# A change to a kernel

A Trainium2 kernel in raw Bass. Each change is traced through the code before it is run; then its result is given, and at the end why.

## The inputs

From the reference program:

~~~python
D_MODEL = 1024
BATCH = 1
SEQ = 512
DEPTH = 1
N_Q_HEADS = 16
N_KV_HEADS = 2
HEAD_DIM = 64
Q_GROUP = N_Q_HEADS // N_KV_HEADS
WINDOW = 128
BLOCK = 128
ATTN_W = N_Q_HEADS * HEAD_DIM
KV_W = N_KV_HEADS * HEAD_DIM
N_BUCKETS = 32
MAX_DISTANCE = 128
LRU_W = D_MODEL
LRU_BLOCKS = 8
LRU_BW = LRU_W // LRU_BLOCKS
CONV_W = 4
LRU_C = 8.0
N_EXPERTS = 16
N_GROUPS = 4
EXPERTS_PER_GROUP = N_EXPERTS // N_GROUPS
TOP_K = 2
EXPERT_FF = 512
ALPHA = (2 * DEPTH) ** 0.25
BETA = (8 * DEPTH) ** -0.25
LN_EPS = 1e-5
IN_SPLITS = (ATTN_W, KV_W, KV_W, LRU_W, LRU_W, D_MODEL, D_MODEL)
IN_W = sum(IN_SPLITS)
kernel_name = "hybrid_swa_rglru_grouped_moe_deepnorm_adaln"
~~~

The reference program's inputs, by name, type and shape:

~~~text
x: float32 [1, 512, 1024]
c: float32 [1, 1024]
ada_w: float32 [1, 1024, 6144]
ada_b: float32 [1, 6144]
w_in: float32 [1, 1024, 5376]
attn_sink: float32 [1, 16]
rel_bias: float32 [32, 16]
conv_w: float32 [1, 4, 1024]
conv_b: float32 [1, 1024]
lru_wa: float32 [1, 8, 128, 128]
lru_ba: float32 [1, 1024]
lru_wx: float32 [1, 8, 128, 128]
lru_bx: float32 [1, 1024]
lru_lambda: float32 [1, 1024]
w_out: float32 [1, 1024, 1024]
ln1_g: float32 [1, 1024]
ln1_b: float32 [1, 1024]
router_w: float32 [1024, 16]
router_b: float32 [16]
moe_w_gate: float32 [1, 16, 1024, 512]
moe_w_up: float32 [1, 16, 1024, 512]
moe_w_down: float32 [1, 16, 512, 1024]
ln2_g: float32 [1, 1024]
ln2_b: float32 [1, 1024]
~~~

## The kernel

This version passes the check below. Parts that the changes do not touch are left out, as marked.

~~~python
import math
from contextlib import ExitStack
import numpy as np
import concourse.bass as bass
from concourse import mybir
ALU = mybir.AluOpType
ACT = mybir.ActivationFunctionType
AX = mybir.AxisListType
F32 = mybir.dt.float32
F32R = mybir.dt.float32r
I32 = mybir.dt.int32
U32 = mybir.dt.uint32
P = 128
D = 1024
KT = D // P
T = 512
NT = T // P
# ... lines 18 to 20 left out
NE, GRP, EPG = 16, 4, 4
FF = 512
FT = FF // P
ALPHA = 2 ** 0.25
# ... lines 25 to 29 left out
TILES = ([("k", 0, COL_K), ("v", 0, COL_V)]
# ... lines 31 to 35 left out
NPROJ = len(TILES)
# ... lines 37 to 39 left out
NU = 16
START = [13 + (3 * n) // 2 for n in range(NU)]
UNIT_AT = {s: n for n, s in enumerate(START)}
NA2 = 16
A2_BUFS = 3
A2_AT = [2 + (11 * n) // NA2 for n in range(NA2)]
SUB = 32
NOVER = 31
# ... lines 48 to 54 stand in the diff
    c = np.zeros((P, C_END + 64 + 2 * P), np.float32)
    c[:, C_ID:C_ID + P] = np.eye(P)
    c[:, C_LOW:C_LOW + P] = np.triu(np.ones((P, P)), 1)
    dist = np.arange(383) - 127
    exact = NBUCKET // 2
    d = np.maximum(dist, 0)
# ... lines 61 to 63 left out
    for j in range(383):
        if 0 <= dist[j] < WIN:
            c[bucket[j], C_HOT + j] = 1.0
        else:
            c[NBUCKET, C_HOT + j] = MASKED
    c[NBUCKET, C_HOT + 383] = MASKED
    c[:, C_TOK:C_TOK + NT] = np.arange(P)[:, None] + P * np.arange(NT)[None]
    c[:, C_EXP:C_EXP + NE] = np.arange(NE)
# ... lines 72 to 77 stand in the diff
    c[:, C_ROW:C_ROW + P] = np.arange(P) % SUB
    return c
def hybrid_layer(nc, x, c, ada_w, ada_b, w_in, attn_sink, rel_bias, conv_w, conv_b, lru_wa, lru_ba,
                 lru_wx, lru_bx, lru_lambda, w_out, ln1_g, ln1_b, router_w, router_b, moe_w_gate,
# ... lines 82 to 89 left out
    with ctx:
# ... lines 91 to 97 left out
        def at(offset, name, shape, dt=F32):
            size = 4 * int(np.prod(shape[1:]))
            assert offset + size <= 229344, name
            return nc.alloc_sbuf_tensor_at(name, shape, dt, offset=offset), offset + size
        KB = 1024
        R_S = region(5 * KB + 768)
        R_A = region(16 * KB)
        R_B = region(16 * KB)
        R_W = region(36 * KB)
        R_Q = region(16 * KB)
        R_U = region(32 * KB)
        R_Y = region(16 * KB)
        R_Z = region(32 * KB)
        R_T = region(38 * KB)
        def small(name, shape, dt=F32):
            t, end = at(small.at, name, shape, dt)
            small.at = (end + 31) // 32 * 32
            assert small.at <= R_A
            return t
        small.at = R_S
        cst = small("cst", [P, C_END])
        ident = cst[:, C_ID:C_ID + P]
        ones = small("ones", [P, P])
# ... lines 121 to 125 left out
        cact = small("cact", [P, KT])
# ... lines 127 to 133 left out
        stats = small("stats", [P, 2, 6])
        aggr = small("aggr", [P, NT, 2])
        rstd = small("rstd", [P, NT])
# ... lines 137 to 141 left out
        x_sb, _ = at(R_A, "x_sb", [P, NT, D])
        uT, _ = at(R_B, "uT", [P, KT, T])
        uh, _ = at(R_U, "uh", [P, KT, T], F32R)
        ul, _ = at(R_U + 16 * KB, "ul", [P, KT, T], F32R)
        wax, _ = at(R_Q + 8 * KB, "wax", [P, 2, KT, P])
        assert R_U == R_Q + 16 * KB and R_Y == R_U + 32 * KB
        ada1, _ = at(R_Q, "ada1", [P, 8, 2 * D])
# ... lines 149 to 151 left out
        q_sb, _ = at(R_Q, "q_sb", [P, KT, T])
        yb, _ = at(R_Y, "yb", [P, KT, T])
        ix, _ = at(R_A, "ix", [P, KT, T])
        dec, _ = at(R_B, "dec", [P, KT, T])
        yh, _ = at(R_A, "yh", [P, KT, T], F32R)
        yl, _ = at(R_B, "yl", [P, KT, T], F32R)
# ... lines 158 to 196 left out
        flip, o = at(o, "flip", [P, P])
        assert o <= R_T + 8 * KB
# ... lines 199 to 204 stand in the diff
            t_, o = at(R_Z + 8 * KB * k, f"woh{k}", [P, D], F32R)
# ... lines 206 to 222 stand in the diff
        lg_ = route("lg_", [P, NT, NE])
        sc = route("sc", [P, NT, NE])
# ... lines 225 to 255 left out
        for i, o_ in enumerate((R_U, R_Z, R_B)):
# ... lines 257 to 269 left out
        ysb = []
        for i in range(2):
# ... lines 272 to 277 stand in the diff
        fin = [[at(R_U + 12 * KB * i + 4 * KB * j, f"fin{i}{j}", [P, D])[0] for j in range(3)] for i in range(NT)]
        psum = ctx.enter_context(nc.psum_tensor("psum", [P, 8, 512], F32))
        bank = [psum[:, i, :] for i in range(8)]
        scores = psum[:, 2:4, :].rearrange("p a (b s) -> p a b s", b=2)
        ptps = psum[:, 4:6, :].rearrange("p a (b h q) -> p a b h q", b=2, h=2)
        XB = (1, 2, 3, 5)
        def sem(name):
            return ctx.enter_context(nc.semaphore(name))
        const_in, param_in, small_in = (sem(n) for n in ("const_in", "param_in", "small_in"))
        x_in = [sem(f"x_in{c}") for c in range(2)]
        ada1_sem = [sem(f"ada1_in{j}") for j in range(8)]
        ada2_sem = [sem(f"ada2_in{j}") for j in range(A2_BUFS)]
        raw_in = [sem(f"raw_in{i}") for i in range(3)]
        gu_in = [[sem(f"gu_in{i}_{half}") for half in range(2)] for i in range(NSLOTS)]
        dn_in = [sem(f"dn_in{i}") for i in range(NSLOTS)]
        gath = [sem(f"gath{i}") for i in range(2)]
        iota_in = sem("iota_in")
        bias_dma, bias_in0, bias_in1, flip_in = sem("bias_dma"), sem("bias_in0"), sem("bias_in1"), sem("flip_in")
# ... lines 296 to 301 stand in the diff
        fgather = [sem(f"fgather{i}") for i in range(NT)]
        names = """setup_done pcol_ps bvec_ps xT_ps u_even u_odd mod1_ps mod1_sb u_hi u_lo split_hi split_lo proj_ps evac
# ... lines 304 to 313 stand in the diff
        ada_v = ada_w[0].rearrange("(p j) n -> p j n", j=8)
        wg_v = moe_w_gate[0].rearrange("e (k p) f -> e p k f", p=P)
# ... lines 316 to 319 left out
        def load_gate_up(sp, e, slot, half):
            ks = slice(4 * half, 4 * half + 4)
            for m, v in enumerate((wg_v, wu_v)):
                sp.dma_start(wgu[slot][m][:, ks, :], v[e][:, ks, :]).then_inc(gu_in[slot][half], 16)
# ... lines 324 to 328 left out
        def _(sp):
            for j in range(8):
                sp.dma_start(ada1[:, j, :], ada_v[:, j, 0:2 * D]).then_inc(ada1_sem[j], 16)
# ... lines 332 to 334 left out
            def load_tile(t):
                if t >= 3:
                    sp.wait_ge(S["split_lo"], t - 2)
# ... lines 338 to 357 left out
            sp.dma_start(wax[:, 1, :, :], lru_wx[0].rearrange("h i j -> i h j")).then_inc(lruw_in, 16)
            for t in range(3, NPROJ + KT):
# ... lines 360 to 365 stand in the diff
                if t == START[12] - 1:
                    load_bias(3)
                if t == 17:
                    for h in range(2):
# ... lines 370 to 402 stand in the diff
            sp.wait_ge(S["ctrl_done"], 1)
            sp.wait_ge(S["idx_ps"], 1)
            sp.dma_start(g2r[:, :], ln2_g[0].partition_broadcast(P)).then_inc(rows_in, 16)
            sp.dma_start(be2r[:, :], ln2_b[0].partition_broadcast(P)).then_inc(rows_in, 16)
            def refill(e, slot, last):
# ... lines 408 to 410 left out
                sp.wait_ge(S["d_ps"], last + 1)
# ... lines 412 to 418 left out
            for t in range(NT):
                sp.wait_ge(S["fin_out"], t + 1)
# ... lines 421 to 423 left out
        def _(pool):
            pool.dma_start(rbs[0:NBUCKET, :], rel_bias).then_inc(S["pool_in"], 16)
            pool.dma_start(sinkt[:, :], attn_sink[0].partition_broadcast(P)).then_inc(S["pool_in"], 16)
            pool.wait_ge(S["u_lo"], 1)
            pool.dma_start(flip[:, :], consts[:, C_FLIP:C_FLIP + P]).then_inc(flip_in, 16)
            for n in range(NA2):
                j, half = n // 2, n % 2
                if n == A2_BUFS:
# ... lines 432 to 440 stand in the diff
                pool.dma_start(ada2[n % A2_BUFS][:, :], ada_v[:, j, (2 + 2 * half) * D:(4 + 2 * half) * D])\
                    .then_inc(ada2_sem[n % A2_BUFS], 16)
            pool.wait_ge(S["ada2_used"], NA2)
            pool.memset(zrow[:, :], 0.0).then_inc(S["z_done"], 1)
            pool.wait_ge(S["z_done"], 1)
            for n in range(7):
# ... lines 447 to 457 stand in the diff
            def gather(par):
                pool.indirect_dma_start(xring[par][:, :], None, u2_g,
                                        bass.IndirectOffsetOnAxis(ap=idn[par][:, 0:1], axis=0)).then_inc(gath[par], 16)
            for par in range(2):
                pool.tensor_copy(idn[par][:, :], idx[:, par:par + 1]).then_inc(S["idn_done"], 1)
                pool.wait_ge(S["idn_done"], par + 1)
                gather(par)
            pool.wait_ge(S["ctrl_done"], 1)
            nblk = pool.value_load(ctrl[0:1, NUM:NUM + 1], min_val=NE, max_val=NBLK)
            with pool.Fori(0, nblk + 1, 2) as b:
                for par in range(2):
# ... lines 469 to 472 left out
                    pool.tensor_copy(idn[par][:, :], idx[:, bass.ds(b + (par + 2), 1)]).then_inc(S["idn_done"], 1)
                    pool.wait_ge(S["xgs_rdy"], b + (par + 1))
                    pool.wait_ge(S["idn_done"], b + (par + 3))
                    pool.sem_inc(S["pool_went"], 1)
                    gather(par)
            for q in y_st:
                pool.wait_ge(q, ((nblk + 1) // 2) * 16 + 16)
            pool.sem_inc(S["pool_went"], 1)
            pool.wait_ge(S["x1_done"], NT)
# ... lines 482 to 486 left out
        def _(act):
            A = act.activation
            act.dma_start(ccol[:, :], c[0].rearrange("(p j) -> p j", j=8)).then_inc(small_in, 16)
            act.dma_start(cst[:, :], consts[:, 0:C_END]).then_inc(const_in, 16)
# ... lines 491 to 503 left out
            A(pcol[:, :], bank[7][:, 0:64], ACT.Copy).then_inc(S["pcol_sb"], 1)
# ... lines 505 to 507 left out
            A(bvec[:, :], psum[0:16, 6, 0:384], ACT.Copy).then_inc(S["bvec_sb"], 1)
            def split(t):
                act.wait_ge(raw_in[t % 3], 16 * (t // 3 + 1))
                if t < NPROJ:
                    if t >= 3:
                        act.wait_ge(S["proj_ps"], t - 2)
                        act.wait_ge(S["split_lo"], t - 2)
                    A(whi[t % 3][:, :, :], raw[t % 3][:, :].rearrange("p (k n) -> p k n", k=KT), ACT.Copy)\
                        .then_inc(S["split_hi"], 1)
                else:
                    k = t - NPROJ
                    act.wait_ge(mod2_out, 16 * 8)
                    act.wait_ge(S["y_zero"], 16 * 8)
                    if k >= 4:
                        act.wait_ge(S["o_ps"], NU)
                        act.wait_ge(S["gelu_done"], KT)
                    A(woh[k][:, :], raw[t % 3][:, :], ACT.Copy).then_inc(S["split_hi"], 1)
            act.wait_ge(S["mod1_sb"], 2)
            for k in range(KT):
                bias_, scale_ = mod1[:, k:k + 1], mod1[:, 8 + k:9 + k]
                if k % 2 == 1:
                    act.wait_ge(S["u_odd"], k // 2 + 1)
                    A(uh[:, k, :], uT[:, k, :], ACT.Copy).then_inc(S["u_hi"], 1)
# ... lines 531 to 537 left out
            def evacuate(s):
                kind, i, _ = TILES[s]
# ... lines 540 to 551 left out
                elif kind == "lg":
# ... lines 553 to 555 left out
                    A(xg[i % 2][:, :], b, ACT.Copy).then_inc(S["evac"], 1)
                elif kind == "gb":
# ... lines 558 to 560 left out
                    A(gt[i % 2][:, :], b, ACT.Tanh, scale=0.5).then_inc(S["evac"], 1)
                else:
# ... lines 563 to 565 left out
                    A(gt[i % 2][:, :], b, ACT.Tanh, scale=0.5).then_inc(S["evac"], 1)
            for s in range(NPROJ + 2):
# ... lines 568 to 570 left out
                if n is not None:
# ... lines 572 to 574 left out
                    if n % 4 == 0:
                        A(ptb[:, :, :, 0, :], ptps[:, :, :, 0, :], ACT.Copy).then_inc(S["pt_sb"], 1)
                    else:
                        A(ptb[:, :, :, :, :], ptps[:, :, :, :, :], ACT.Copy).then_inc(S["pt_sb"], 1)
# ... lines 579 to 585 left out
                if 0 <= i < KT:
# ... lines 587 to 589 left out
                    A(yb[:, i, :], dec[:, i, :], ACT.Tanh, scale=k8[:, i:i + 1]).then_inc(S["t_done"], 1)
                if s == 13:
                    act.wait_ge(S["t_done"], KT)
# ... lines 593 to 597 left out
                if s in (6, 8):
                    h = 1 if s == 6 else 0
                    act.wait_ge(S["v_ps"], 5 - h)
                    A(kk[h][:, :], bank[4 + h], ACT.Copy).then_inc(S["v_sb"], 1)
                if s == 6:
                    act.wait_ge(S["v_ps"], 3)
                    A(vv[:, :, :], bank[4].rearrange("p (t n) -> p t n", t=NT), ACT.Copy).then_inc(S["v_sb"], 1)
                if s == 4:
                    act.wait_ge(S["v_ps"], 1)
                    A(kk[0][:, :], bank[4], ACT.Copy).then_inc(S["v_sb"], 1)
                    act.wait_ge(S["v_ps"], 2)
                    A(tt[0][:, :], bank[5], ACT.Copy).then_inc(S["v_sb"], 1)
                n = UNIT_AT.get(s - 4)
                if n is not None:
                    hg, blk_ = n // 4, n % 4
                    act.wait_ge(S["o_ps"], n + 1)
                    A(q_sb[:, 2 * hg:2 * hg + 2, blk_ * P:(blk_ + 1) * P],
                      bank[6][:, 0:256].rearrange("p (i q) -> p i q", i=2), ACT.Copy).then_inc(S["ya_done"], 1)
# ... lines 616 to 630 left out
                if 0 <= i < KT:
                    act.wait_ge(S["y_done"], i + 1)
                    A(yh[:, i, :], q_sb[:, i, :], ACT.Copy).then_inc(S["y_hi"], 1)
# ... lines 634 to 654 stand in the diff
            for q in y_st:
                act.sem_inc(q, 16)
            act.wait_ge(S["rt_exp"], 1)
            A(tiny[:, 0, :], tiny[:, 0, :], ACT.Silu).then_inc(S["rt_exp"], 1)
            def gated(b):
                act.wait_ge(S["gu_ps"], b + 1)
                A(hsil[64:128, :], psum[0:64, 0, 0:256], ACT.Silu).then_inc(S["silu_done"], 1)
# ... lines 662 to 665 left out
            def y_out(b, par, stored):
                act.wait_ge(S["d_ps"], b + 1)
                act.wait_ge(y_st[par], stored)
                A(ysb[par][:, :], bank[3][:, 0:256], ACT.Copy).then_inc(S["y_ev"], 1)
                act.wait_ge(S["y_ev"], b + 2)
# ... lines 671 to 678 left out
            nblk = act.value_load(ctrl[0:1, NUM:NUM + 1], min_val=NE, max_val=NBLK)
# ... lines 680 to 688 left out
            def weigh(t):
                act.wait_ge(fgather[t], 32)
                A(fin[t][1][:, :], fin[t][1][:, :], ACT.Copy, scale=wA[:, t:t + 1]).then_inc(S["fin_a"], 1)
            def moments(t):
                z, spare = fin[t][0][:, :], fin[t][1][:, :]
                act.wait_ge(S["fin_z"], t + 1)
                A(spare, z, ACT.Copy, accum_out=fsum[:, t, 0:1]).then_inc(S["fin_s"], 1)
                act.wait_ge(S["fin_s"], 3 * t + 1)
                A(fsum[:, t, 1:2], fsum[:, t, 0:1], ACT.Copy, scale=-1.0 / D).then_inc(S["fin_s"], 1)
# ... lines 698 to 700 left out
                A(rstd[:, t:t + 1], fsum[:, t, 2:3], ACT.Sqrt, bias=epst[:, 0:1], scale=1.0 / D).then_inc(S["fin_sqrt"], 1)
# ... lines 702 to 707 left out
        def _(dve):
            V = nc.vector
            n_order = [0]
            def mark(ins):
                n_order[0] += 1
                ins.then_inc(S["dve_order"], 1)
                return n_order[0]
            def chain(ins):
                dve.wait_ge(S["dve_order"], mark(ins))
# ... lines 717 to 722 stand in the diff
            chain(V.tensor_scalar(tiny[:, 2, :], lam, -1.0, None, ALU.mult))
            chain(V.tensor_tensor(tiny[:, 1, :], tiny[:, 2, :], lam, ALU.min))
# ... lines 725 to 727 left out
            V.tensor_tensor(cact[:, :], ccol[:, :], tiny[:, 0, :], ALU.mult).then_inc(S["c_done"], 1)
            dve.wait_ge(S["c_done"], 1)
            def split(t):
                dve.wait_ge(S["split_hi"], t + 1)
                if t < NPROJ:
                    r3 = raw[t % 3][:, :].rearrange("p (k n) -> p k n", k=KT)
                    V.tensor_tensor(wlo[t % 3][:, :, :], r3, whi[t % 3][:, :, :].bitcast(F32), ALU.subtract)\
                        .then_inc(S["split_lo"], 1)
                else:
                    k = t - NPROJ
                    V.tensor_tensor(wol[k][:, :], raw[t % 3][:, :], woh[k][:, :].bitcast(F32), ALU.subtract)\
                        .then_inc(S["split_lo"], 1)
# ... lines 740 to 748 left out
            def u_low(k):
# ... lines 750 to 754 left out
                V.tensor_tensor(ul[:, k, :], uT[:, k, :], uh[:, k, :].bitcast(F32), ALU.subtract).then_inc(S["u_lo"], 1)
# ... lines 756 to 773 left out
                chain(V.tensor_scalar(tiny[:, 5, :], tiny[:, 5, :], 1.0 / m, None, ALU.add))
            chain(V.scalar_tensor_tensor(tiny[:, 5, :], tiny[:, 5, :], 2.0, tiny[:, 3, :], ALU.mult, ALU.mult))
# ... lines 776 to 791 stand in the diff
                    dve.wait_ge(S["exp_done"], 5 * (n + 1))
                    chain(V.tensor_tensor(rden[:, r, :], rsum[:, r, :], sm[:, r, :], ALU.add))
# ... lines 794 to 800 left out
                if n is not None:
# ... lines 802 to 808 left out
                    for a in range(2):
                        k_ = mark(V.tensor_tensor(ssb[n % 2][:, a, :, 0:hi], scores[:, a, :, 0:hi],
                                                  bias[hg % 2][:, a, :, 0:hi], ALU.add))
                    dve.wait_ge(S["dve_order"], k_)
                    chain(V.tensor_reduce(mx[:, r, :].rearrange("p (a b) -> p a b", a=2), sl, AX.X, ALU.max))
                    chain(V.tensor_tensor(mx[:, r, :], mx[:, r, :], sinkp[:, 4 * hg:4 * hg + 4], ALU.max))
                    k_ = mark(V.tensor_scalar(negm[:, r, :], mx[:, r, :], -1.0, None, ALU.mult))
                    dve.wait_ge(S["dve_order"], k_)
# ... lines 817 to 825 left out
                if 0 <= i < KT:
                    dve.wait_ge(S["evac"], AT["lx", i] + 1)
# ... lines 828 to 833 left out
                    for j in range(1, 4):
                        ins = V.scalar_tensor_tensor(v[:, :], xpad[:, j:j + T], pcol[:, 8 * j + i:8 * j + i + 1],
# ... lines 836 to 840 left out
                if 14 <= s <= 16:
                    for i in ((0, 1), (2, 3, 4), (5, 6, 7))[s - 14]:
                        dve.wait_ge(S["ta_done"], i + 1)
                        k_ = mark(V.tensor_tensor(tt[i % 2][:, :], dec[:, i, :], dec[:, i, :], ALU.mult))
                        dve.wait_ge(S["dve_order"], k_)
# ... lines 846 to 855 left out
                if 0 <= i < KT:
                    dve.wait_ge(S["sq_done"], i + 1)
                    chain(V.tensor_scalar(gt[i % 2][:, :], gt[i % 2][:, :], 0.044715, 1.0, ALU.mult, ALU.add))
                    dve.wait_ge(S["evac"], AT["lg", i] + 1)
# ... lines 860 to 868 left out
                if 0 <= i < KT:
                    dve.wait_ge(S["evac"], AT["gb", i] + 1)
# ... lines 871 to 874 left out
                if 0 <= i < KT:
                    dve.wait_ge(S["evac"], AT["ga", i] + 1)
# ... lines 877 to 881 left out
                if 0 <= i < KT:
                    dve.wait_ge(S["y_hi"], i + 1)
# ... lines 884 to 924 stand in the diff
            b3 = [P, NT, NE]
            chain(V.tensor_reduce(red[:, 0, :], lgp, AX.X, ALU.max))
            V.tensor_tensor(lg_[:, :, :], lgp, red[:, 0, :].unsqueeze(2).to_broadcast(b3), ALU.subtract)\
                .then_inc(S["rt_exp_in"], 1)
            mark(V.memset(mpre[:, 0, :], 0.0))
# ... lines 930 to 955 left out
            for r in range(2):
                v = r2[:, r, :, :].rearrange("p t (g e) -> p (t g) e", g=GRP)
                k_ = mark(V.scalar_tensor_tensor(v, rank[:, :, :], float(r), gb_, ALU.is_equal, ALU.mult))
            dve.wait_ge(S["dve_order"], k_)
# ... lines 960 to 968 left out
            k_ = of_choice(wr[:, :, :], sc[:, :, :].unsqueeze(1).to_broadcast(two))
            dve.wait_ge(S["dve_order"], k_)
# ... lines 971 to 1025 left out
            def gate_times_up(b):
                dve.wait_ge(S["silu_done"], b + 1)
                V.tensor_tensor(h_sb[64:128, :], psum[64:128, 0, 0:256], hsil[64:128, :], ALU.mult).then_inc(S["h_done_m"], 1)
            def h_columns(b):
# ... lines 1030 to 1042 stand in the diff
                dve.wait_ge(S["fin_a"], t + 1)
                chain(V.scalar_tensor_tensor(z[:, :], yb_[:, :], wB[:, t:t + 1], ya_[:, :], ALU.mult, ALU.add))
                chain(V.tensor_tensor(z[:, :], z[:, :], gate2r[:, :], ALU.mult))
                V.tensor_tensor(z[:, :], z[:, :], x1[:, t, :], ALU.add).then_inc(S["fin_z"], 1)
            def normalise(t):
# ... lines 1048 to 1051 left out
                V.scalar_tensor_tensor(z[:, :], z[:, :], rstd[:, t:t + 1], be2r[:, :], ALU.mult, ALU.add)\
                    .then_inc(S["fin_out"], 1)
# ... lines 1054 to 1059 left out
        def _(pe):
            mmul = nc.tensor.matmul
            pe.sem_inc(S["xT_m_ps"], 1)
# ... lines 1063 to 1075 stand in the diff
            for j in range(8):
                pe.wait_ge(ada1_sem[j], 16)
                modulate(j, ada1[:, j, :], bank[4], S["mod1_ps"])
            pe.wait_ge(S["mod1_row"], 1)
            for c in range(4):
                ins = nc.tensor.transpose(bank[0][:, c * P:(c + 1) * P], mod1row[:, c * P:(c + 1) * P], ident)
# ... lines 1082 to 1092 left out
            def project(s):
                h, l = whi[s % 3], wlo[s % 3]
                pe.wait_ge(S["split_lo"], s + 1)
                if s >= 2:
                    pe.wait_ge(S["evac"], s - 1)
                elif s == 1:
                    pe.wait_ge(S["u_lo"], KT)
                for k in range(KT):
                    if s == 0:
                        pe.wait_ge(S["u_lo"], k + 1)
                    mmul(bank[s % 2], h[:, k, :], uh[:, k, :], start=(k == 0), stop=False)
                    mmul(bank[s % 2], h[:, k, :], ul[:, k, :], start=False, stop=False)
                    ins = mmul(bank[s % 2], l[:, k, :], uh[:, k, :], start=False, stop=(k == KT - 1))
                ins.then_inc(S["proj_ps"], 1)
            for s in range(NPROJ):
                project(s)
# ... lines 1109 to 1115 stand in the diff
                    for t in range(NT):
                        ins = nc.tensor.transpose(bank[4][:, t * P:(t + 1) * P], kk[1][:, t * P:(t + 1) * P], ident)
                    ins.then_inc(S["v_ps"], 1)
                    for t in range(NT):
                        ins = nc.tensor.transpose(bank[5][:, t * P:(t + 1) * P], tt[0][:, t * P:(t + 1) * P], ident)
                    ins.then_inc(S["v_ps"], 1)
                if s == 5:
                    pe.wait_ge(S["v_sb"], 2)
                    mmul(bank[4], flip[:, :], tt[0][:, :], start=True, stop=True).then_inc(S["v_ps"], 1)
                if s in (5, 7):
                    h = 1 if s == 5 else 0
                    if h == 0:
                        pe.wait_ge(S["v_sb"], 4)
# ... lines 1129 to 1133 left out
                    ins.then_inc(S["v_ps"], 1)
                n = UNIT_AT.get(s - 3)
                if n is not None:
                    blk_, kv = n % 4, n // 8
                    pe.wait_ge(S["pt_sb"], n + 1)
                    pe.wait_ge(S["v_sb"], 5)
# ... lines 1140 to 1149 left out
                if n is not None:
# ... lines 1151 to 1153 left out
                    for a in range(2):
                        for b in range(2):
                            for half in ([0] if n % 4 == 0 else [0, 1]):
                                ins = nc.tensor.transpose(ptps[:, a, b, half, :],
                                                          ssb[n % 2][:, a, b, half * P:(half + 1) * P], ident)
                    ins.then_inc(S["pt_ps"], 1)
                n = UNIT_AT.get(s)
                if n is not None:
                    hg, blk_ = n // 4, n % 4
                    j0, hi = (3 - blk_) * P, P if blk_ == 0 else 256
# ... lines 1164 to 1170 stand in the diff
                        for a in range(2):
                            rows_ = slice(64 * a, 64 * a + 64)
                            ins = mmul(scores[:, a, b, 0:hi], q_sb[rows_, 2 * hg + b, blk_ * P:(blk_ + 1) * P],
# ... lines 1174 to 1176 left out
                if 0 <= i < KT:
# ... lines 1178 to 1180 left out
                        pe.wait_ge(S["er_done"], i)
                        pe.wait_ge(S["ti_done"], i)
                    mmul(bank[6], wax[:, 0, i, :], xc[i % 2][:, :], start=True, stop=True).then_inc(S["lr_ps"], 1)
# ... lines 1184 to 1206 stand in the diff
                cols = slice(n * 512, (n + 1) * 512)
# ... lines 1208 to 1243 stand in the diff
            mmul(f, ones[:, :], mpre[:, :, :].rearrange("p t e -> p (t e)"), start=False, stop=True)
            mmul(bank[7][:, 64:80], ones[:, :], mtot[:, :], start=True, stop=True, skip_group_check=True)\
# ... lines 1246 to 1257 left out
            def h_transpose(b):
# ... lines 1259 to 1263 left out
                ins.then_inc(S["hT_ps"], 1)
# ... lines 1265 to 1274 left out
            def down(b, slot, landed):
                pe.wait_ge(S["hT_sb"], b + 1)
                pe.wait_ge(S["y_ev"], b + 1)
# ... lines 1278 to 1282 left out
                ins.then_inc(S["d_ps"], 1)
# ... lines 1284 to 1307 left out
            nblk = pe.value_load(ctrl[0:1, NUM:NUM + 1], min_val=NE, max_val=NBLK)
            h_transpose(nblk - 1)
            down(nblk - 1, 0, 32 * 6)
            pe.wait_ge(S["d_ps"], nblk)
            for done in ("gu_ps", "xT_m_ps", "d_ps"):
                pe.sem_inc(S[done], 1)
# ... lines 1314 to 1329 left out
~~~

## The check

Each version is built for the chip and then run in the instruction-level simulator with its race detector on. The run must end, and the outputs must be finite and agree with the reference within bounds. A version can fail by a data race, a semaphore race, a deadlock, NaN or inf, wrong values, a read of memory that it has not written, or a refusal by the build. The simulator fills memory that was never written with NaN and refuses most reads of bytes that still belong to an earlier tile. The race detector takes semaphore waits and drains, with what follows from them, as order. Queue order serves between TensorE's matmuls and transposes, except in the row-tile case below; on another engine it does not order a compute instruction's write after an earlier compute instruction's read, whatever the distance. It also counts as data races, when nothing orders them, two engines on one PSUM bank and 32-partition quadrant, reads included; two matmuls from different row tiles of one tiling mode into one bank and quadrant; and two Pool instructions in which different Q7 cores both read or both write the same 16 partitions, the cores being counted from each operand's start partition. A wait on an engine's compute instruction covers its earlier compute instructions. Most reads of SBUF or PSUM bytes last written under another tensor's name are refused, padding included.

## Change 1, to the kernel above

~~~diff
--- before.py
+++ after.py
@@ -48,7 +48,7 @@
 NBLK = NE + NOVER
 TCOL = NBLK + 5
 NSLOTS = 3
-C_ID, C_LOW, C_HOT, C_TOK, C_EXP, C_LT, C_GT, C_COLG, C_END = 0, 128, 256, 640, 644, 660, 676, 692, 693
+C_ID, C_LOW, C_HOT, C_TOK, C_EXP, C_LT, C_GT, C_COLG, C_SEL, C_END = 0, 128, 256, 640, 644, 660, 676, 692, 693, 709
 C_IOTA, C_ROW, C_FLIP = C_END, C_END + 64, C_END + 64 + P
 FIRST, MORE, LAST, NUM = 0, NE, 2 * NE, 3 * NE
 def constants():
@@ -72,6 +72,7 @@
     i, j = np.arange(4)[:, None], np.arange(4)[None]
     c[:, C_LT:C_LT + 16] = (i < j).astype(np.float32).ravel()
     c[:, C_GT:C_GT + 16] = (i > j).astype(np.float32).ravel()
+    c[:, C_SEL:C_SEL + NE] = np.arange(P)[:, None] % 32 == np.arange(NE)[None]
     c[:, C_COLG] = np.arange(P) // SUB
     c[:, C_IOTA:C_IOTA + 64] = np.arange(64)
     c[:, C_FLIP:C_FLIP + P] = np.eye(P)[::-1]
@@ -199,6 +200,7 @@
         ada2 = [at(R_Z + 8 * KB * i, f"ada2_{i}", [P, 2 * D])[0] for i in range(A2_BUFS)]
         adab2, _ = at(R_Z + 24 * KB, "adab2", [P, 2, 512])
         mod2row, _ = at(R_Z + 28 * KB, "mod2row", [P, 2, 512])
+        ln1row, _ = at(R_T + 12 * KB, "ln1row", [P, 2, 512])
         zrow, _ = at(R_Z, "zrow", [P, D])
         woh, wol = [], []
         for k in range(KT):
@@ -206,17 +208,18 @@
             woh.append(t_)
             t_, _ = at(o, f"wol{k}", [P, D], F32R)
             wol.append(t_)
-        rows = [at(R_W + 12 * KB + 4 * KB * i, f"row{i}", [P, D])[0] for i in range(6)]
-        gate1r, g1r, b1r, a2r, b2r, zt = rows
+        rows = [at(R_W + 12 * KB + 4 * KB * i, f"row{i}", [P, D])[0] for i in range(4)]
+        gate1r, a2r, b2r, zt = rows
         u2 = [at(R_W + 4 * KB * i, f"u2_{i}", [P, D])[0] for i in range(2)]
-        u2T = [at(o_, f"u2T{i}", [P, KT, P])[0] for i, o_ in enumerate((R_W + 8 * KB, R_A + 12 * KB))]
+        u2T = [at(o_, f"u2T{i}", [P, KT, P])[0] for i, o_ in enumerate((R_W + 8 * KB, R_T + 33 * KB))]
+        lgT, _ = at(R_T + 37 * KB, "lgT", [P, P])
         x1, _ = at(R_Q, "x1", [P, NT, D])
         def route(name, shape, dt=F32):
             t, route.at = at(route.at, name, shape, dt)
             route.at = (route.at + 31) // 32 * 32
             return t
         route.at = R_A
-        rw = small("rw_sb", [P, KT, NE])
+        rw = small("rw_sb", [P, KT, 32])
         rbr = small("rbr_sb", [1, NE])
         idx = route("idx", [P, TCOL], U32)
         ctrl = route("ctrl", [P, NUM + 1], I32)
@@ -272,6 +275,9 @@
             t_, o = at(o, f"ysb{i}", [P, 256])
             ysb.append(t_)
         gate2r, o = at(o, "gate2r", [P, D])
+        g1r, o = at(o, "g1r", [P, D])
+        b1r, o = at(o, "b1r", [P, D])
+        assert o <= R_T + 38 * KB
         g2r, _ = at(R_A + 8 * KB, "g2r", [P, D])
         be2r, _ = at(R_A + 12 * KB, "be2r", [P, D])
         fsum = small("fsum", [P, NT, 3])
@@ -296,6 +302,7 @@
         late_in = sem("late_in")
         bias_in = [bias_in0, bias_in1]
         lruw_in, mod2_out, rows_in, x1_in = (sem(n) for n in ("lruw_in", "mod2_out", "rows_in", "x1_in"))
+        ln1_in = sem("ln1_in")
         u2_st = [sem(f"u2_st{i}") for i in range(2)]
         y_st = [sem(f"y_st{i}") for i in range(2)]
         out_st = sem("out_st")
@@ -304,10 +311,10 @@
             pcol_sb exp_small dve_order c_done bvec_sb conv_done lr_ps li_ps er_done ti_done
             ix_done ta_done m2_done sqrt_done h_done sc_ps mod1_row logit_done exp_done pt_ps pt_sb o_ps pn_done
             ya_done sq_done g_arg g_tanh gelu_done yb_done y_done y_hi y_lo ada2_used
-            mod2_row wout_ps ln_sqrt_in ln_sqrt xn_done x1_done u2_done u2T_ps u2T_sb logits_ps
+            mod2_raw mod2_row wout_ps ln_sqrt_in ln_sqrt x1_done u2_done u2T_ps u2T_sb part_ps part_sb logits_ps
             rt_exp_in rt_exp m_done pos_ps ctrl_done pool_went pe_went y_zero z_done idx_ready onehots idx_ps
             fin_a fin_z fin_s fin_sqrt xT_m_ps xgs_rdy xs_rdy gu_ps silu_done h_done_m
-            hT_ps hT_sb d_ps y_ev fin_n fin_out xn_used v_ps v_sb idn_done pool_in t_done""".split()
+            hT_ps hT_sb d_ps y_ev fin_n fin_out v_ps v_sb idn_done pool_in t_done""".split()
         S = {n: sem(n) for n in names}
         block = ctx.enter_context(nc.Block())
         w_in_v = w_in[0].rearrange("(k p) n -> p k n", p=P)
@@ -360,6 +367,8 @@
                 load_tile(t)
                 if t == 10:
                     load_bias(0)
+                if t == START[4] - 3:
+                    sp.wait_ge(S["mod2_row"], 2)
                     load_bias(1)
                 if t == START[8] - 1:
                     load_bias(2)
@@ -370,33 +379,33 @@
                         sp.wait_ge(S["mod2_row"], h + 1)
                         for g in range(4):
                             sp.dma_start(mod_d[h, g:g + 1, :], mod2row[32 * g:32 * g + 1, h, :]).then_inc(mod2_out, 16)
-            sp.wait_ge(S["proj_ps"], NPROJ)
             sp.wait_ge(mod2_out, 16 * 8)
             mod_flat = mod_d.rearrange("h g n -> (h g n)")
             def row_of(i):
                 return mod_flat[i * D:(i + 1) * D].partition_broadcast(P)
+            sp.wait_ge(S["proj_ps"], NPROJ - 2)
             sp.dma_start(gate1r[:, :], row_of(0)).then_inc(rows_in, 16)
-            sp.dma_start(g1r[:, :], ln1_g[0].partition_broadcast(P)).then_inc(rows_in, 16)
-            sp.dma_start(b1r[:, :], ln1_b[0].partition_broadcast(P)).then_inc(rows_in, 16)
+            sp.wait_ge(S["proj_ps"], NPROJ)
+            sp.dma_start(a2r[:, :], row_of(3)).then_inc(rows_in, 16)
             sp.dma_start(b2r[:, :], row_of(1)).then_inc(rows_in, 16)
-            sp.dma_start(a2r[:, :], row_of(2)).then_inc(rows_in, 16)
+            load_gate_up(sp, 0, 0, 0)
             sp.wait_ge(S["y_lo"], KT)
             for t in range(NT):
                 sp.dma_start(x1[:, t, :], x[0, t * P:(t + 1) * P, :]).then_inc(x1_in, 16)
-            load_gate_up(sp, 0, 0, 0)
             load_gate_up(sp, 0, 0, 1)
             load_down(sp, 0, 0)
             sp.wait_ge(S["wout_ps"], 2 * NT)
             sp.dma_start(iota[:, :], consts[:, C_IOTA:C_IOTA + 64 + P]).then_inc(iota_in, 16)
-            sp.dma_start(gate2r[:, :], row_of(3)).then_inc(rows_in, 16)
+            sp.dma_start(gate2r[:, :], row_of(2)).then_inc(rows_in, 16)
             load_gate_up(sp, 1, 1, 0)
             load_gate_up(sp, 1, 1, 1)
             load_down(sp, 1, 1)
-            sp.wait_ge(S["x1_done"], NT)
             sp.wait_ge(S["u2_done"], NT)
             for q in u2_st:
                 sp.wait_ge(q, 16 * NT // 2)
             sp.wait_ge(S["logits_ps"], NT)
+            sp.dma_start(g1r[:, :], ln1_g[0].partition_broadcast(P)).then_inc(ln1_in, 16)
+            sp.dma_start(b1r[:, :], ln1_b[0].partition_broadcast(P)).then_inc(ln1_in, 16)
             load_gate_up(sp, 2, 2, 0)
             load_gate_up(sp, 2, 2, 1)
             load_down(sp, 2, 2)
@@ -432,9 +441,14 @@
                     for h in range(2):
                         for g in range(4):
                             lo_ = 2 * D + (4 * h + g) * 512
-                            pool.dma_start(adab2[32 * g:32 * g + 32, h, :],
+                            gg = (g + 2 * h) % 4
+                            pool.dma_start(adab2[32 * gg:32 * gg + 32, h, :],
                                            ada_b[0, lo_:lo_ + 512].partition_broadcast(32)).then_inc(late_in, 16)
-                    pool.dma_start(rw[:, :, :], router_w.rearrange("(k p) e -> p k e", p=P)).then_inc(late_in, 16)
+                    for h, v in enumerate((ln1_g, ln1_b)):
+                        for g in range(2):
+                            pool.dma_start(ln1row[64 + 32 * g:96 + 32 * g, h, :],
+                                           v[0, g * 512:(g + 1) * 512].partition_broadcast(32)).then_inc(late_in, 16)
+                    pool.dma_start(rw[:, :, 0:NE], router_w.rearrange("(k p) e -> p k e", p=P)).then_inc(late_in, 16)
                     pool.dma_start(rbr[:, :], router_b.rearrange("(a e) -> a e", a=1)).then_inc(late_in, 16)
                 if n >= A2_BUFS:
                     pool.wait_ge(S["ada2_used"], n - A2_BUFS + 1)
@@ -447,11 +461,6 @@
                 pool.dma_start(y_d[(NE + 4 * n) * SUB:(NE + 4 * n) * SUB + P, :], zrow[:, :]).then_inc(S["y_zero"], 16)
             pool.dma_start(y_d[(NBLK - 3) * SUB:(NBLK + 1) * SUB, :], zrow[:, :]).then_inc(S["y_zero"], 16)
             pool.wait_ge(S["y_zero"], 16 * 8)
-            for t in range(NT):
-                pool.wait_ge(S["xn_done"], t + 1)
-                pool.tensor_tensor(x1[:, t, :], zt[:, :], g1r[:, :], ALU.mult).then_inc(S["xn_used"], 1)
-                pool.wait_ge(S["xn_used"], t + 1)
-                pool.tensor_tensor(x1[:, t, :], x1[:, t, :], b1r[:, :], ALU.add).then_inc(S["x1_done"], 1)
             for q in u2_st:
                 pool.wait_ge(q, 16 * NT // 2)
             pool.wait_ge(S["idx_ready"], 1)
@@ -634,21 +643,37 @@
             def ln_sqrt(t):
                 act.wait_ge(S["ln_sqrt_in"], t + 1)
                 A(rstd[:, t:t + 1], aggr[:, t, 1:2], ACT.Sqrt, bias=epst[:, 0:1]).then_inc(S["ln_sqrt"], 1)
-            ln_sqrt(0)
-            ln_sqrt(1)
-            for t in range(NT):
+            def store_u2(t):
                 act.wait_ge(S["u2_done"], t + 1)
                 act.dma_start(u2_d[t * P:(t + 1) * P, :], u2[t % 2][:, :]).then_inc(u2_st[t % 2], 16)
-                act.wait_ge(S["u2T_ps"], t + 1)
-                if t == 1:
-                    act.wait_ge(S["wout_ps"], 2 * NT)
+            def u2_columns(t):
                 if t >= 2:
-                    act.wait_ge(S["logits_ps"], t - 1)
-                b0 = 4 * (1 - t % 2)
-                A(u2T[t % 2][:, :, :], psum[:, b0:b0 + 2, :].rearrange("p a (k n) -> p (a k) n", k=4), ACT.Copy)\
-                    .then_inc(S["u2T_sb"], 1)
-                if t + 2 < NT:
-                    ln_sqrt(t + 2)
+                    act.wait_ge(S["part_ps"], t - 1)
+                for half in range(2):
+                    act.wait_ge(S["u2T_ps"], 2 * t + half + 1)
+                    A(u2T[t % 2][:, 4 * half:4 * half + 4, :], bank[4 + half].rearrange("p (k n) -> p k n", k=4), ACT.Copy)\
+                        .then_inc(S["u2T_sb"], 1)
+            def logit_parts(t):
+                act.wait_ge(S["part_ps"], t + 1)
+                if t >= 1:
+                    act.wait_ge(S["logits_ps"], t)
+                A(lgT[:, :], bank[6][:, 128:256], ACT.Copy).then_inc(S["part_sb"], 1)
+            ln_sqrt(0)
+            store_u2(0)
+            ln_sqrt(1)
+            u2_columns(0)
+            store_u2(1)
+            logit_parts(0)
+            u2_columns(1)
+            ln_sqrt(2)
+            store_u2(2)
+            logit_parts(1)
+            u2_columns(2)
+            ln_sqrt(3)
+            logit_parts(2)
+            store_u2(3)
+            u2_columns(3)
+            logit_parts(3)
             act.wait_ge(S["rt_exp_in"], 1)
             A(sc[:, :, :], lg_[:, :, :], ACT.Exp).then_inc(S["rt_exp"], 1)
             act.sem_inc(S["y_ev"], 1)
@@ -717,6 +742,7 @@
             V.memset(ones[:, :], 1.0).then_inc(S["setup_done"], 1)
             V.memset(rbs[NBUCKET:NBUCKET + 1, :], 1.0).then_inc(S["setup_done"], 1)
             V.memset(xpad[:, 0:3], 0.0).then_inc(S["setup_done"], 1)
+            V.memset(rw[:, :, NE:32], 0.0).then_inc(S["setup_done"], 1)
             V.memset(epst[:, :], EPS).then_inc(S["setup_done"], 1)
             dve.wait_ge(S["pcol_sb"], 1)
             lam = pcol[:, 56:64]
@@ -776,16 +802,24 @@
             chain(V.scalar_tensor_tensor(tiny[:, 5, :], tiny[:, 2, :], 0.0, tiny[:, 5, :], ALU.max, ALU.add))
             mark(V.tensor_scalar(k8[:, :], tiny[:, 5, :], LRU_C, None, ALU.mult))
             mark(V.tensor_scalar(nk8[:, :], tiny[:, 5, :], -LRU_C, None, ALU.mult))
-            dve.wait_ge(S["setup_done"], 4)
+            dve.wait_ge(S["setup_done"], 5)
             dve.wait_ge(S["pool_in"], 16 * 2)
             chain(V.tensor_copy(sinkp[:, :].rearrange("p (g a b) -> p g a b", g=4, a=2),
                                 sinkt[:, :].rearrange("p (g b a) -> p g a b", g=4, a=2)))
             for s in range(NPROJ + 2):
                 if s == A2_AT[-1] + 1:
                     dve.wait_ge(S["ada2_used"], NA2)
-                    dve.wait_ge(late_in, 16 * 10)
+                    dve.wait_ge(late_in, 16 * 14)
                     for h in range(2):
-                        V.tensor_tensor(mod2row[:, h, :], bank[2 + h], adab2[:, h, :], ALU.add).then_inc(S["mod2_row"], 1)
+                        V.tensor_tensor(mod2row[:, h, :], bank[2 + h], adab2[:, h, :], ALU.add).then_inc(S["mod2_raw"], 1)
+                    dve.wait_ge(S["mod2_raw"], 2)
+                    gate1_, shift2, scale2 = mod2row[0:64, 0, :], mod2row[64:P, 0, :], mod2row[64:P, 1, :]
+                    g1_, b1_ = ln1row[64:P, 0, :], ln1row[64:P, 1, :]
+                    chain(V.tensor_scalar(scale2, scale2, 1.0, None, ALU.add))
+                    mark(V.tensor_scalar(gate1_, gate1_, 0.5, None, ALU.mult))
+                    chain(V.tensor_tensor(b1_, b1_, scale2, ALU.mult))
+                    V.tensor_tensor(scale2, scale2, g1_, ALU.mult).then_inc(S["mod2_row"], 1)
+                    V.tensor_tensor(shift2, shift2, b1_, ALU.add).then_inc(S["mod2_row"], 1)
                 n = UNIT_AT.get(s - 2)
                 if n is not None:
                     r = n % 4
@@ -884,41 +918,30 @@
                     dve.wait_ge(S["y_done"], i + 1)
                     V.tensor_tensor(yl[:, i, :], q_sb[:, i, :], yh[:, i, :].bitcast(F32), ALU.subtract)\
                         .then_inc(S["y_lo"], 1)
-            dve.wait_ge(rows_in, 16 * 5)
-            mark(V.tensor_scalar(gate1r[:, :], gate1r[:, :], 0.5, None, ALU.mult))
-            chain(V.tensor_scalar(a2r[:, :], a2r[:, :], 1.0, None, ALU.add))
-            chain(V.tensor_tensor(zt[:, :], b1r[:, :], a2r[:, :], ALU.mult))
-            mark(V.tensor_tensor(a2r[:, :], a2r[:, :], g1r[:, :], ALU.mult))
-            chain(V.tensor_tensor(b2r[:, :], b2r[:, :], zt[:, :], ALU.add))
-            mark(V.tensor_scalar(g1r[:, :], g1r[:, :], ALPHA, None, ALU.mult))
-            chain(V.tensor_scalar(b1r[:, :], b1r[:, :], ALPHA, None, ALU.mult))
+            dve.wait_ge(rows_in, 16 * 3)
             dve.wait_ge(x1_in, 16 * NT)
             for t in range(NT):
                 b0 = 2 * (t % 2)
-                yv = psum[:, b0:b0 + 2, :].rearrange("p a n -> p (a n)")
+                yv, z = psum[:, b0:b0 + 2, :].rearrange("p a n -> p (a n)"), x1[:, t, :]
                 dve.wait_ge(S["wout_ps"], 2 * (t + 1))
                 if t >= 1:
-                    dve.wait_ge(S["xn_used"], t)
                     dve.wait_ge(S["u2_done"], t)
                 V.tensor_tensor(zt[:, :], yv, gate1r[:, :], ALU.mult).then_inc(S["fin_n"], 1)
                 dve.wait_ge(S["fin_n"], t + 1)
-                chain(V.scalar_tensor_tensor(zt[:, :], x1[:, t, :], ALPHA, zt[:, :], ALU.mult, ALU.add))
+                chain(V.scalar_tensor_tensor(z, z, ALPHA, zt[:, :], ALU.mult, ALU.add))
                 for a in range(2):
-                    k_ = mark(V.bn_stats(stats[:, a, :], zt[:, a * 512:(a + 1) * 512]))
+                    k_ = mark(V.bn_stats(stats[:, a, :], x1[:, t, a * 512:(a + 1) * 512]))
                 dve.wait_ge(S["dve_order"], k_)
                 V.bn_aggr(aggr[:, t, :], stats[:, :, :].rearrange("p a b -> p (a b)")).then_inc(S["ln_sqrt_in"], 1)
                 dve.wait_ge(S["ln_sqrt_in"], t + 1)
+                chain(V.scalar_tensor_tensor(zt[:, :], z, aggr[:, t, 0:1], a2r[:, :], ALU.subtract, ALU.mult))
                 dve.wait_ge(S["ln_sqrt"], t + 1)
                 chain(V.reciprocal(rstd[:, t:t + 1], rstd[:, t:t + 1]))
-                V.tensor_scalar(zt[:, :], zt[:, :], aggr[:, t, 0:1], rstd[:, t:t + 1], ALU.subtract, ALU.mult)\
-                    .then_inc(S["xn_done"], 1)
-                dve.wait_ge(S["xn_done"], t + 1)
                 if t >= 2:
-                    dve.wait_ge(S["u2T_ps"], t - 1)
+                    dve.wait_ge(S["u2T_ps"], 2 * (t - 1))
                     dve.wait_ge(u2_st[t % 2], 16 * (t // 2))
-                v = u2[t % 2][:, :]
-                chain(V.tensor_tensor(v, zt[:, :], a2r[:, :], ALU.mult))
-                V.tensor_tensor(v, v, b2r[:, :], ALU.add).then_inc(S["u2_done"], 1)
+                V.scalar_tensor_tensor(u2[t % 2][:, :], zt[:, :], rstd[:, t:t + 1], b2r[:, :], ALU.mult, ALU.add)\
+                    .then_inc(S["u2_done"], 1)
             dve.wait_ge(S["logits_ps"], NT)
             dve.wait_ge(S["wout_ps"], 2 * NT)
             lgp = bank[6][:, 0:64].rearrange("p (t e) -> p t e", t=NT)
@@ -1030,13 +1053,25 @@
                 dve.wait_ge(S["hT_ps"], b + 1)
                 V.tensor_copy(hT[:, :, :, :], bank[2][:, 0:128].rearrange("p (c a i) -> p c a i", c=2, a=2))\
                     .then_inc(S["hT_sb"], 1)
+            def settle(t):
+                z = x1[:, t, :]
+                chain(V.scalar_tensor_tensor(z, z, aggr[:, t, 0:1], g1r[:, :], ALU.subtract, ALU.mult))
+                V.scalar_tensor_tensor(z, z, rstd[:, t:t + 1], b1r[:, :], ALU.mult, ALU.add).then_inc(S["x1_done"], 1)
+            dve.wait_ge(ln1_in, 32)
+            mark(V.tensor_scalar(rstd[:, :], rstd[:, :], ALPHA, None, ALU.mult))
+            chain(V.tensor_scalar(b1r[:, :], b1r[:, :], ALPHA, None, ALU.mult))
+            settle(0)
             gate_times_up(0)
+            for b in range(1, NT):
+                h_columns(b - 1)
+                settle(b)
+                gate_times_up(b)
             nblk = dve.value_load(ctrl[0:1, NUM:NUM + 1], min_val=NE, max_val=NBLK)
-            with dve.Fori(1, nblk) as b:
+            with dve.Fori(NT, nblk) as b:
                 h_columns(b - 1)
                 gate_times_up(b)
             h_columns(nblk - 1)
-            dve.wait_ge(rows_in, 16 * 8)
+            dve.wait_ge(rows_in, 16 * 6)
             dve.wait_ge(S["x1_done"], NT)
             def residual(t):
                 z, ya_, yb_ = fin[t]
@@ -1063,13 +1098,14 @@
             pe.wait_ge(const_in, 16)
             pe.wait_ge(param_in, 16 * 9)
             nc.tensor.transpose(bank[7][:, 0:64], prm[:, :], ident[0:64, 0:64]).then_inc(S["pcol_ps"], 1)
-            pe.wait_ge(S["setup_done"], 4)
+            pe.wait_ge(S["setup_done"], 5)
             pe.wait_ge(S["pool_in"], 16 * 2)
             mmul(psum[0:NQ, 6, 0:384], rbs[:, :], cst[0:NBUCKET + 1, C_HOT:C_HOT + 384], start=True, stop=True)\
                 .then_inc(S["bvec_ps"], 1)
-            def modulate(j, weights, out_, done):
+            def modulate(j, weights, out_, done, turn=0):
                 for g in range(4):
-                    ins = mmul(out_[32 * g:32 * g + 32, :], cact[:, j:j + 1].to_broadcast([P, 32]),
+                    r = 32 * ((g + turn) % 4)
+                    ins = mmul(out_[r:r + 32, :], cact[:, j:j + 1].to_broadcast([P, 32]),
                                weights[:, g * 512:(g + 1) * 512], start=(j == 0), stop=(j == 7))
                 ins.then_inc(done, 1)
             pe.wait_ge(S["c_done"], 1)
@@ -1109,7 +1145,7 @@
                 for n in range(NA2):
                     if A2_AT[n] == s:
                         pe.wait_ge(ada2_sem[n % A2_BUFS], 16 * (n // A2_BUFS + 1))
-                        modulate(n // 2, ada2[n % A2_BUFS], bank[2 + n % 2], S["ada2_used"])
+                        modulate(n // 2, ada2[n % A2_BUFS], bank[2 + n % 2], S["ada2_used"], 2 * (n % 2))
                 if s == 3:
                     pe.wait_ge(S["evac"], 2)
                     pe.wait_ge(flip_in, 16)
@@ -1164,7 +1200,7 @@
                     pe.wait_ge(S["evac"], AT["q", 2 * hg + 1] + 1)
                     pe.wait_ge(S["v_sb"], 5)
                     if n == 0:
-                        pe.wait_ge(S["mod2_row"], 2)
+                        pe.wait_ge(S["mod2_raw"], 2)
                     if n >= 1:
                         pe.wait_ge(S["logit_done"], n)
                     for b in range(2):
@@ -1184,23 +1220,30 @@
                     mmul(bank[7], wax[:, 1, i, :], xc[i % 2][:, :], start=True, stop=True).then_inc(S["li_ps"], 1)
             def to_router(t):
                 pe.wait_ge(S["u2_done"], t + 1)
-                if t == 1:
-                    pe.wait_ge(S["fin_n"], 3)
-                if t >= 2:
-                    pe.wait_ge(S["u2T_sb"], t - 1)
-                for k in range(KT):
-                    ins = nc.tensor.transpose(psum[:, 4 * (1 - t % 2) + k // 4, (k % 4) * P:(k % 4 + 1) * P],
-                                              u2[t % 2][:, k * P:(k + 1) * P], ident)
-                ins.then_inc(S["u2T_ps"], 1)
+                for half in range(2):
+                    if t >= 1:
+                        pe.wait_ge(S["u2T_sb"], 2 * t - 1 + half)
+                    for k in range(4 * half, 4 * half + 4):
+                        ins = nc.tensor.transpose(psum[:, 4 + half, (k % 4) * P:(k % 4 + 1) * P],
+                                                  u2[t % 2][:, k * P:(k + 1) * P], ident)
+                    ins.then_inc(S["u2T_ps"], 1)
+            def logit_parts(t):
+                if t == 0:
+                    pe.wait_ge(late_in, 16 * 14)
+                if t >= 1:
+                    pe.wait_ge(S["part_sb"], t)
+                for half in range(2):
+                    pe.wait_ge(S["u2T_sb"], 2 * t + half + 1)
+                    for g in range(4):
+                        ins = mmul(psum[32 * g:32 * g + 32, 6, 128:256], rw[:, 4 * half + g, :], u2T[t % 2][:, 4 * half + g, :],
+                                   start=(half == 0), stop=(half == 1), skip_group_check=True)
+                ins.then_inc(S["part_ps"], 1)
             def logits(t):
-                pe.wait_ge(S["u2T_sb"], t + 1)
-                if t == 0:
-                    pe.wait_ge(late_in, 16 * 10)
+                pe.wait_ge(S["part_sb"], t + 1)
                 o_ = bank[6][:, t * NE:(t + 1) * NE]
-                mmul(o_, ones[0:1, :], rbr[:, :], start=True, stop=False)
-                for k in range(KT):
-                    ins = mmul(o_, u2T[t % 2][:, k, :], rw[:, k, :], start=False, stop=(k == KT - 1))
-                ins.then_inc(S["logits_ps"], 1)
+                mmul(o_, ones[0:1, :], rbr[:, :], start=True, stop=False, skip_group_check=True)
+                mmul(o_, lgT[:, :], cst[:, C_SEL:C_SEL + NE], start=False, stop=True, skip_group_check=True)\
+                    .then_inc(S["logits_ps"], 1)
             def out_product(t, n, k):
                 o_ = bank[2 * (t % 2) + n]
                 a, b = yh[:, k, t * P:(t + 1) * P], yl[:, k, t * P:(t + 1) * P]
@@ -1208,36 +1251,36 @@
                 mmul(o_, a, woh[k][:, cols], start=(k == 0), stop=False)
                 mmul(o_, a, wol[k][:, cols], start=False, stop=False)
                 return mmul(o_, b, woh[k][:, cols], start=False, stop=(k == KT - 1))
-            for k in range(KT):
-                pe.wait_ge(S["y_lo"], k + 1)
-                pe.wait_ge(S["split_lo"], NPROJ + k + 1)
-                if k == 0:
-                    pe.wait_ge(S["evac"], NPROJ)
+            def out_tile(t):
+                if t == 1:
                     pe.wait_ge(S["logit_done"], NU)
-                for t in range(2):
-                    if k < KT - 2:
-                        for n in range(2):
-                            out_product(t, n, k)
-            for t in range(2):
-                for k in range(KT - 2, KT):
+                if t >= 2:
+                    pe.wait_ge(S["fin_n"], t - 1)
+                for k in range(KT):
+                    if t == 0:
+                        pe.wait_ge(S["y_lo"], k + 1)
+                        pe.wait_ge(S["split_lo"], NPROJ + k + 1)
+                        if k == 0:
+                            pe.wait_ge(S["evac"], NPROJ)
                     for n in range(2):
                         ins = out_product(t, n, k)
                 ins.then_inc(S["wout_ps"], 2)
-            for t in range(2, NT):
-                for n in range(2):
-                    pe.wait_ge(S["fin_n"], t - 1)
-                    for k in range(KT):
-                        ins = out_product(t, n, k)
-                    ins.then_inc(S["wout_ps"], 1)
-                    if t == 3 and n == 0:
-                        to_router(0)
+            out_tile(0)
+            out_tile(1)
+            to_router(0)
+            out_tile(2)
+            logit_parts(0)
             to_router(1)
             logits(0)
+            out_tile(3)
+            logit_parts(1)
             to_router(2)
             logits(1)
+            logit_parts(2)
+            to_router(3)
             logits(2)
-            to_router(NT - 1)
-            logits(NT - 1)
+            logit_parts(3)
+            logits(3)
             pe.wait_ge(S["m_done"], 1)
             f = bank[7][:, 0:64]
             mmul(f, cst[:, C_LOW:C_LOW + P], mm[:, :, :].rearrange("p t e -> p (t e)"), start=True, stop=False)
~~~

### Trace

1. The hunks, in order.
 - Constants: a new 16-column C_SEL at 693..708; C_END goes 693 to 709.
 - ln1row is placed at R_T+12 KB (4 KB). rows shrinks from 6 to 4 (g1r and b1r move after gate2r). u2T[1] moves to R_T+33 KB (4 KB), lgT takes R_T+37 KB (512 B), and rw widens to [P,8,32].
 - Semaphores: ln1_in, mod2_raw, part_ps, part_sb are added; xn_done and xn_used go.
 - SP: load_bias(1) moves behind mod2_row>=2; row loads and gate/up loads are reordered.
 - Pool: adab2 rows are rotated, ln1 loads added, the x1 loop removed.
 - Act: the evacuation sequence is rewritten. DVE: the mod2 fold, the layer norm, settle in the first blocks.
 - PE: the rotated modulate, split logits in bank 6, out_tile order.

2. C_SEL: `np.arange(P)[:, None] % 32 == np.arange(NE)[None]` gives a [128,16] selector. The consts width is C_END+64+256, and C_IOTA, C_ROW and C_FLIP derive from C_END. cst loads columns 0:C_END. The selector sums partitions e, 32+e, 64+e, 96+e into expert e. Closed.

3. Small space. cst grows 64 B (693*4=2772, padded 2784; 709*4=2836, padded 2848). rw grows from 512 to 1024 B, so small grows 576 B in all. R_S is 5 KB+768 = 5888 B. The region line is not altered and the other small tensors are partly left out, so the total cannot be formed; the assertion `small.at <= R_A` is the build's guard. Regions total 5.75+16+16+36+16+32+16+32+38=207.75 KB, unchanged.

4. R_T: does `gate2r, g1r, b1r` fit 38 KB? The assertion checks o, whose start is in left-out lines. u2T[1] spans 33 to 37 KB and lgT 37 to 37.5 KB, possibly over b1r. b1r and g1r are loaded by SP after `logits_ps >= NT`, which follows every u2T read and the lgT reads on PE; ordered.

5. ln1row at R_T+12..16 KB: which tensor lives there? The flip assertion puts flip below R_T+8 KB, and the bias buffers lie somewhere in R_T. `if t == START[4] - 3: sp.wait_ge(S["mod2_row"], 2)` before load_bias(1) suggests bias[1] holds ln1row's bytes. START[4]=13+6=19, so t=16. The old code loaded bias 1 at t==10. Does waiting at t=16 stall the tile loads into a cycle? mod2_row comes at DVE s=A2_AT[-1]+1. A2_AT[15]=2+165//16=12, so s=13. Its DVE work needs ada2_used 16 (PE s=12) and late_in. PE s=12 needs tile 12's split, loaded at t=12 before the wait. SP has issued tiles 0..16 by t=16, so no cycle. The old mod2_row wait was at t==17, where mod_d stores follow. Unit 4, using bias[1], occurs at PE s=19 and its DVE add at s=21; loaded in time.

6. Is adab2 alignment right? PE `modulate(..., 2 * (n % 2))`: half 1 puts g into rows 32*((g+2)%4), and Pool puts h=1's bias at (g+2)%4. Half 0 rows: 0-63 gate1 (g=0,1), 64-127 shift2. Half 1: g=0,1 is scale2 at rows 64..127, g=2,3 is gate2 at rows 0..63. Thus shift2, scale2 and ln1row[64:128] all start at partition 64, so no DVE pair of SBUF inputs differs in quadrant.

7. The mod_d stores use row 32g for g in 0..3: h=0 gives gate1, shift2; h=1 rows 0,1 are gate2, rows 2,3 scale2. row_of(0)=gate1, row_of(1)=shift2, row_of(2)=gate2, row_of(3)=scale2. SP loads a2r from 3, b2r from 1, gate2r from 2. Correct.

8. The store's wait: `sp.wait_ge(S["mod2_row"], h + 1)` with h=0 passes at 1, which is the scale2 write; but shift2, increment 2, lies in h=0. SP has already waited mod2_row>=2 at t=16, so both are done. The gate1 halving is marked before, and the increment comes from a later DVE instruction, which the check says covers earlier ones. `shift2 + b1_`: b1_ came from a chained op. `scale2*g1_` is after chained scale2 and chained b1_ (reading the old scale2). Order held: b1*(1+scale), then scale*g1. The write of scale2 after chained b1_ read is waited.

9. late_in: adab2 8 + ln1row 4 + rw 1 + rbr 1 = 14; both waiters use 16*14. ln1row destination: 64+32g..96+32g for g=0,1, all covered. Pool's wait before those loads covers R_T+12 KB's earlier owner? Lines are left out; the earlier owner is unseen.

10. rw pad: `V.memset(rw[:, :, NE:32], 0.0)` raises setup_done to 5; both printed waits use 5. PE's logit_parts reads rw after late_in and after setup_done 5. The memset is a DVE write under the name rw and the DMA's columns are 0:16; disjoint. Act may wait on setup_done for epst in left-out lines; an earlier threshold of 4 there would be stale by one instruction, which is not shown.

11. ⁠gate1r at R_W+12 KB is loaded at proj_ps>=NPROJ-2, before the last projections. R_W holds raw/whi/wlo, 3 slots of 4 KB each in 36 KB. Which array sits at 12..16 KB? If whi is 12..24, gate1r is whi[0], and slot (NPROJ-3)%3 is read last by tile NPROJ-3, so proj_ps>=NPROJ-2 covers it only if slot 0 is that one. TILES: k, v plus q 8, lx, lg, gb, ga 8 each gives 2+40=42. Hence NPROJ=42, NPROJ-3=39, 39%3=0. Tile 39 uses slot 0 and proj_ps 40 means it is finished; DVE's wlo read of whi precedes. If the array there is raw, raw slot 0 would be refilled by w_out tiles; the old rows at the same place show otherwise. a2r, b2r, zt occupy 16..28 KB: after proj_ps NPROJ; zt is DVE-written after rows_in. b2r in 20..24 and zt in 24..28 follow likewise.

12. load_gate_up(0,0,0) moves ahead of `y_lo >= KT`, behind proj_ps NPROJ. The placement loop gives slot 0 R_U, which is uh/ul. All uh/ul reads on PE are project(), finished at proj_ps 42. Half 0 of gate and up: ks 0:4 at FF=512 is 8 KB each; gate at R_U..+16 KB, up at +16..32 KB. That stays inside R_U, since the tensor is 32 KB for both. A layout with other tenants in R_U is left out.

13. DVE norm: z = ALPHA*x1 + zt in place, stats on x1, zt=(z-mean)*a2r, u2=zt*rstd+b2r. Before, wait rows_in 3: gate1r, a2r, b2r are the first three; x1 loads after. Pending gate2r makes 4; left are g2r, be2r, so 6; final wait 96 agrees. Can gate2r fill 16*3 early? SP issues it after wout_ps 8, and wout tiles 2,3 need fin_n, which follows the DVE wait. Safe. fin_n waits: t=2 needs 1, t=3 needs 2; good. zt reuse: u2_done>=t covers its reader.

14. wout_ps increments: `ins.then_inc(S["wout_ps"], 2)` per tile; the total is 8. Does out_tile(1), banks 2/3, wait logit_done NU? Yes; scores are read by DVE. out_tile(0), banks 0/1, waits evac NPROJ.

15. to_router banks 4/5: prior users include ptps (pt_sb)? PE issued o products after pt_sb waits, for all NU units; banks 4,5 also serve kk. XB includes 5 for evac. Covered. u2T_sb counts: t=1 half 0 waits 2-1+0=1, half 1 waits 2; t=3: 5, 6. Act copies pair with u2T_ps 2t+half+1. Good.

16. Bank 6 columns 128:256: parts start per 32-row column tile. The start clears has_written across bank×quadrant, including the logits columns 0:64; the Trainium skill says bits, not data, are cleared, so finished logits stay. logit_parts(1) is issued after logits(0) completes its group in queue order, and logits(1) after parts(1). For t=1: part_sb>=1 is waited before writing. Parts(1) start while Act reads bank 6? Act's read t=0 done by part_sb 1. Sequence logits(1) then logit_parts(2): Act's copy(1) done, since logits(1) waits part_sb 2. logits(0) and Act: waits part_sb 1. Next, logit copy(0) on Act reads bank 6 after part_ps 1; between them PE does to_router(1) in banks 4/5 only. No collision. Initial bank 6 use by lr/o evacuation: ya_done and earlier readers are complete before y_lo KT.

17. Act/PE cycle test. Act: store_u2(0), ln_sqrt(1) needs wout 4, then u2_columns(0). PE: to_router(0) follows out_tile(1). logit_parts(0) needs u2T_sb 2; Act reaches it after ln_sqrt(1). store_u2(1) needs DVE u2(1), fed by ln_sqrt(1). PE out_tile(2) needs fin_n 1. ln_sqrt(2) comes after u2_columns(1), needing to_router(1), which needs u2_done 2; available. PE out_tile(3) needs fin_n 2. Act logit_parts(1) needs logits_ps 1, and PE logits(0) precedes. u2_columns(2) needs to_router(2), u2_done 3, from ln_sqrt(2). ln_sqrt(3) needs wout 8; done. DVE u2(3) waits u2T_ps 4 and u2_st[1] 16: both reached. store_u2(3) follows. No cycle.

18. settle in blocks: DVE does `settle(0)`, with rstd scaled by ALPHA and b1r by ALPHA, the second in `chain(...)`, whose wait covers both. rstd is still wanted by u2? finished. The result (z-mean)*g1*rstd*ALPHA+ALPHA*b1 equals the old one. x1_done counts 4 via 4 settles. Pool's x1_done wait at its end and residual's are fine. Fori(NT, nblk) with nblk>=16 runs 4..; h_columns order 0,1,2 then 3. Waits inside with b now literal ints work in printed helpers.
 Semaphore mark/chain: dve_order counts are static and no chain sits within the printed loop.

19. g1r/b1r in R_T: SP loads them after logits_ps NT. ysb and gate2r are neighbours; prior R_T tenants include u2T[1] and lgT, whose last PE readers precede logits_ps 4. But gathers, xring and the hidden R_T tensors start later and their locations are unseen.

20. Weighing: the riskiest new access is the bias[1] reload over ln1row, closed by the mod2_row wait at t=16; next is gate1r over whi slot 0, closed by proj_ps 40. Only hidden layout remains: small space and R_T aliases. Nothing printed leads to a failure, so the forecast is a pass.

Verdict before the run: it passes the check (chance of passing: 71 in 100).

### Result

The version passed the check. It also gave the right result on a Trainium2 chip.

## Why change 1 passed

A near version failed with a data race:

~~~text
RaceCondition: Single-core race (core 0)
WRITE(row3_144) without proper synchronization with prior op READ(row3_144) which is DVE instruction #444, but this WRITE is only synchronized with DVE instructions through #443.
[cut]
~~~

From that version to this one:

~~~diff
--- before.py
+++ after.py
@@ -925,4 +925,6 @@
                 yv, z = psum[:, b0:b0 + 2, :].rearrange("p a n -> p (a n)"), x1[:, t, :]
                 dve.wait_ge(S["wout_ps"], 2 * (t + 1))
+                if t >= 1:
+                    dve.wait_ge(S["u2_done"], t)
                 V.tensor_tensor(zt[:, :], yv, gate1r[:, :], ALU.mult).then_inc(S["fin_n"], 1)
                 dve.wait_ge(S["fin_n"], t + 1)
~~~

The weakest place is the reuse of `zt`. The change makes the last instruction of each layer-norm pass, `V.scalar_tensor_tensor(u2[t % 2][:, :], zt[:, :], ...)`, read `zt` itself. Only `u2_done` marks it, and no wait follows it within the pass. In the older kernel the last `zt` read on the Vector engine sat inside `chain(...)`, and the Pool read had the `xn_used` wait.

The next pass overwrites `zt` with `V.tensor_tensor(zt[:, :], yv, gate1r[:, :], ALU.mult)`. The retained `dve.wait_ge(S["u2_done"], t)` orders that write after the read.

The near version lacks this wait. Its message names a write to `row3`, the fourth entry of `rows`, which is `zt`. The write is ordered only through #443, while the read is #444. Likely #443 is the chained reciprocal, #444 the `u2` instruction of t=0, and the write that of t=1. `wout_ps` does not help: tiles 0 and 1 precede `to_router(0)`, `out_tile(2)` precedes `to_router(1)`, and `out_tile(3)` precedes `to_router(2)`.

The deciding rule comes from the check's text: off TensorE, queue order does not order a compute instruction's write after an earlier compute instruction's read. The Trainium skill's Vector page says a next op waits for the pipe to empty but that one which is not held starts earlier, and its measured stale cases are reads after writes. The near version on the chip: not run.

The trace in hindsight. The forecast was right. Step 13 decided it with "zt reuse: u2_done>=t covers its reader", the line whose absence raised the race. Step 20 instead called "the bias[1] reload over ln1row" the riskiest access, an overlap that rests on left-out lines.

One detail is false: step 5 puts unit 4's DVE add at s=21. The printed `UNIT_AT.get(s - 2)` block at that s first waits for the unit's `exp_done`, so the bias add and the maximum that the exponentials need must run at an earlier s. The order of the `bias[1]` load behind `mod2_row` does not depend on it. The recount agrees on 576 B of growth in small, 42 tiles, 14 `late_in` loads, 6 `rows_in` loads, `A2_AT[15]` = 12 and `START[4]` = 19.

Steps 3, 4, 5, 9, 10, 11, 12, 15, 16 and 19 lean in part on left-out lines, chiefly for placement and earlier bank users. The pass settles for the checker that space fits and that no alias or stale `setup_done` threshold is refused. The chip run shows a right result.

To carry over. When fused instructions make the last, unchained instruction of a loop pass the reader of a single-buffered scratch tile, check that a wait that covers that instruction, or an explicit drain, stands before the next pass overwrites the tile, even on the same Vector queue.
